# A change to a kernel

A Trainium2 kernel in Tile. Each change is traced through the code before it is run; then its result is given, and at the end why.

## The inputs

From the reference program:

~~~python
D_MODEL = 1024
BATCH = 1
SEQ = 1024
DEPTH = 1
DEC_BATCH = 1
DEC_SEQ = 1024
PAST_LEN = 128
D_MIX = D_MODEL
MLA_HEADS = 4
NOPE_DIM = 128
ROPE_DIM = 64
V_DIM = 128
QK_DIM = NOPE_DIM + ROPE_DIM
Q_LORA = 256
KV_LORA = 128
ROPE_THETA = 10000.0
Q_BLOCK = 128
MLA_WIDTH = MLA_HEADS * V_DIM
FOURIER_WIDTH = D_MIX - MLA_WIDTH
F_GROUPS = 8
F_GROUP_DIM = FOURIER_WIDTH // F_GROUPS
D_IN = Q_LORA + KV_LORA + ROPE_DIM + FOURIER_WIDTH
D_FF = int(math.ceil(8 * D_MODEL / 3 / 256) * 256)
N_MOD = 6
EPS = 1e-6
kernel_name = "hybrid_mla_fnet_adaln_encoder"
_drawn_inputs = setup_inputs
def setup_inputs(seed: int = 0) -> dict:
    key = jax.random.key(seed)
    ks = jax.random.split(key, 24)
    f32 = jnp.float32
    def nrm(k, shape, fan_in, mult=1.0):
        return jax.random.normal(k, shape, f32) * (mult * fan_in ** -0.5)
    def gain(k, shape):
        return 1.0 + 0.05 * jax.random.normal(k, shape, f32)
    return {
        "x_prompt": jax.random.normal(ks[0], (BATCH, SEQ, D_MODEL), f32),
        "x_sample": jax.random.normal(ks[1], (DEC_BATCH, DEC_SEQ, D_MODEL), f32),
        "c_prompt": jax.random.normal(ks[2], (BATCH, D_MODEL), f32),
        "c_sample": jax.random.normal(ks[3], (DEC_BATCH, D_MODEL), f32),
        "w_ada": nrm(ks[4], (DEPTH, D_MODEL, N_MOD * D_MODEL), D_MODEL, 0.5),
        "b_ada": 0.02 * jax.random.normal(ks[5], (DEPTH, N_MOD * D_MODEL), f32),
        "g_mix": gain(ks[6], (DEPTH, D_MODEL)),
        "w_in": nrm(ks[7], (DEPTH, D_MODEL, D_IN), D_MODEL),
        "g_q_lat": gain(ks[8], (DEPTH, Q_LORA)),
        "w_uq": nrm(ks[9], (DEPTH, Q_LORA, MLA_HEADS * QK_DIM), Q_LORA),
        "g_kv_lat": gain(ks[10], (DEPTH, KV_LORA)),
        "w_ukv": nrm(ks[11], (DEPTH, KV_LORA, MLA_HEADS * (NOPE_DIM + V_DIM)), KV_LORA),
        "w_four": nrm(ks[12], (DEPTH, F_GROUPS, F_GROUP_DIM, F_GROUP_DIM), F_GROUP_DIM),
        "w_out": nrm(ks[13], (DEPTH, D_MIX, D_MODEL), D_MIX),
        "g_ffn": gain(ks[14], (DEPTH, D_MODEL)),
        "w_gate": nrm(ks[15], (DEPTH, D_MODEL, D_FF), D_MODEL),
        "w_up": nrm(ks[16], (DEPTH, D_MODEL, D_FF), D_MODEL),
        "w_down": nrm(ks[17], (DEPTH, D_FF, D_MODEL), D_FF),
        "g_final": gain(ks[18], (D_MODEL,)),
    }
def setup_inputs(seed=0):
    import zlib
    import numpy as np
    out = dict(_drawn_inputs(seed))
    spreads = {}
    factors = {'b_ada': 2.799,
     'g_mix': 6.41,
     'g_q_lat': 8.0,
     'w_uq': 3.144,
     'g_kv_lat': 8.0,
     'g_ffn': 3.898}
    for name, (base, spread) in spreads.items():
        noise = np.random.default_rng([zlib.crc32(name.encode()), seed]).standard_normal(out[name].shape)
        drawn = base * np.exp(spread * noise) if base else spread * noise
        out[name] = __import__('jax').numpy.asarray(drawn.astype(out[name].dtype))
    for name, factor in factors.items():
        out[name] = (out[name] * factor).astype(out[name].dtype)
    return out
~~~

## The kernel

This version passes the check below. Parts that the changes do not touch are left out, as marked.

~~~python
import functools
import math
from contextlib import ExitStack
import numpy as np
import concourse.bass as bass
import concourse.tile as tile
from concourse import mybir
from concourse.masks import make_identity
from concourse._compat import with_exitstack
F32 = mybir.dt.float32
F32R = mybir.dt.float32r
BF16 = mybir.dt.bfloat16
# ... lines 13 to 17 left out
P = 128
D = 1024
N = 1024
NC = D // P
HEADS = 4
NOPE = 128
ROPE = 64
VD = 128
QL = 256
KVL = 128
# ... lines 28 to 34 stand in the diff
EPS = 1e-6
SCALE = 1.0 / math.sqrt(NOPE + ROPE)
NCOS = 256
NNYQ = 24
NZC = NCOS + NNYQ
NZS = 256
NCS = NZC + NZS
NTE = 258
NT = 514
@with_exitstack
def hybrid_encoder_kernel(ctx: ExitStack, tc: tile.TileContext, a: dict):
    nc = tc.nc
    here = {}
    def rd(t):
        return t.bitcast(F32)
    def split(hi, lo, src):
        here["a"] = nc.scalar.copy(hi, src).ins
        here["v"] = nc.vector.tensor_tensor(out=lo, in0=src, in1=rd(hi), op=ALU.subtract).ins
    def behind():
        st = ExitStack()
        st.enter_context(tc.issue_after(here["a"]))
        st.enter_context(tc.issue_after(here["v"]))
# ... lines 57 to 61 left out
    const = ctx.enter_context(tc.tile_pool(name="const", bufs=1))
    tiny = ctx.enter_context(tc.tile_pool(name="tiny", bufs=4))
    dram = ctx.enter_context(tc.tile_pool(name="dram", bufs=1, space=DRAM))
    ident = const.tile([P, P], F32, name="ident")
    make_identity(nc, ident)
    identr = const.tile([P, P], F32R, name="identr")
    nc.vector.tensor_copy(identr, ident)
# ... lines 69 to 72 left out
    def rstd(ms, n):
        v = tiny.tile([P, 2], F32, name="rs_v")[:, :n]
        y = tiny.tile([P, 2], F32, name="rs_y")[:, :n]
        w = tiny.tile([P, 2], F32, name="rs_w")[:, :n]
        r = tiny.tile([P, 2], F32, name="rs_r")[:, :n]
        nc.gpsimd.tensor_scalar(out=v, in0=ms, scalar1=EPS, scalar2=None, op0=ALU.add)
        nc.gpsimd.tensor_tensor(out=y, in0=v, in1=mhalf[:, :n], op=ALU.pow)
        nc.gpsimd.tensor_tensor(out=w, in0=y, in1=y, op=ALU.mult)
        nc.gpsimd.tensor_tensor(out=w, in0=w, in1=v, op=ALU.mult)
        nc.gpsimd.tensor_scalar(out=w, in0=w, scalar1=-0.5, scalar2=1.5, op0=ALU.mult, op1=ALU.add)
        here["p"] = nc.gpsimd.tensor_tensor(out=r, in0=w, in1=y, op=ALU.mult).ins
        return r
    s1 = [const.tile([P, NC], F32, name=f"s1_{s}") for s in range(2)]
    sh1 = [const.tile([P, NC], F32, name=f"sh1_{s}") for s in range(2)]
    s2 = [const.tile([P, NC], F32, name=f"s2_{s}") for s in range(2)]
    sh2 = [const.tile([P, NC], F32, name=f"sh2_{s}") for s in range(2)]
# ... lines 89 to 91 left out
    wo_d = dram.tile([P, 4, D], F32, name="wo_d")
    wm_d = [dram.tile([P, 4, D], F32, name=f"wm_d{s}") for s in range(2)]
    wn_d = [dram.tile([NNYQ, D], F32, name=f"wn_d{s}") for s in range(2)]
# ... lines 95 to 97 left out
    fo_d = [dram.tile([N, D], F32, name=f"fo_d{s}") for s in range(2)]
    x2_d = [dram.tile([N, D], F32, name=f"x2_d{s}") for s in range(2)]
    s_d = [dram.tile([7, NF // 2, P, 512], F32, name=f"s_d{s}") for s in range(2)]
    t_d = dram.tile([4, NF // 2, P, 512], F32, name="t_d")
    h2_d = [dram.tile([P, NC, N], F32, name=f"h2_d{s}") for s in range(2)]
    xs = [a["x0"], a["x1"]]
# ... lines 104 to 106 left out
    def add(out, x, y, eng):
        eng.tensor_tensor(out=out, in0=x, in1=y, op=ALU.add)
    def rows(j, u):
        return slice(512 * u + P * j, 512 * u + P * j + P)
    def mod_vecs(mr, bank, bT, gT, bcol, gi, sv, shv):
        pt = bank().rearrange("p (a b) -> p a b", a=4)
        for c in range(4):
            nc.tensor.transpose(pt[:, c, :], mr[:, c * P : (c + 1) * P], ident)
        for s in range(2):
            for j in range(2):
                nc.vector.tensor_tensor(
                    out=shv[s][:, 4 * j : 4 * j + 4], in0=pt[:, :, 32 * j + s],
                    in1=bT[:, bcol + 4 * j : bcol + 4 * j + 4], op=ALU.add)
                nc.vector.tensor_tensor(
                    out=sv[s][:, 4 * j : 4 * j + 4], in0=pt[:, :, 64 + 32 * j + s],
                    in1=bT[:, bcol + 8 + 4 * j : bcol + 12 + 4 * j], op=ALU.add)
            nc.vector.tensor_scalar(out=sv[s], in0=sv[s], scalar1=1.0, scalar2=None, op0=ALU.add)
            nc.vector.tensor_tensor(out=sv[s], in0=sv[s], in1=gT[:, gi, :], op=ALU.mult)
# ... lines 125 to 129 left out
    with ExitStack() as st:
# ... lines 131 to 134 left out
        def bank():
            return pp.tile([P, 512], F32, tag="b", name="bank")
        def xtile():
            return w2.tile([P, D], F32, tag="x", name="xt", bufs=4)
        def stile(name):
            return w.tile([P, 512], F32, tag="sk", name=name, bufs=3)
        wuqT = w.tile([P, HEADS, QL], F32, tag="hh0", name="wuqT")
# ... lines 142 to 168 left out
        def mod_mm(key, c, wt):
            if c == 0:
                mods[key] = bank()
# ... lines 172 to 174 left out
        def mod_row(key):
            mr = stile("modrow")
            nc.vector.tensor_copy(mr, mods.pop(key))
            return mr
        def fold_loads():
            wukT = w.tile([P, HEADS, KVL], F32, tag="lh", name="wukT", bufs=2)
            nc.sync.dma_start(wukT, a["wukT"])
            nc.sync.dma_start(wuqT, a["wuqT"])
            gkvr = w.tile([P, KVL], F32, tag="t1", name="gkvr", bufs=2)
# ... lines 184 to 187 left out
        def fold_q(wukT, gkvr, gq):
            for h in range(HEADS):
                ps = bank().rearrange("p (a b) -> p a b", a=4)
                for c in range(2):
                    nc.tensor.matmul(ps[:, c, :], wuqT[:, h, c * P : (c + 1) * P], wukT[:, h, :], start=True, stop=True)
                    nc.vector.scalar_tensor_tensor(
                        out=wq[:, c, h * P : (h + 1) * P], in0=ps[:, c, :], scalar=gq[:, c : c + 1], in1=gkvr,
                        op0=ALU.mult, op1=ALU.mult)
# ... lines 196 to 198 left out
        def fold_out(h, wo2, wuvT, gq):
            for g in range(2):
                gs = slice(512 * g, 512 * g + 512)
                ps = bank()
                nc.tensor.matmul(ps, wuvT[:, h, :], wo2[:, h % 2, gs], start=True, stop=True)
                so = stile("so")
                nc.vector.tensor_scalar(out=so, in0=ps, scalar1=gq[:, 2:3], scalar2=None, op0=ALU.mult)
                (nc.gpsimd if h < 2 else nc.sync).dma_start(wo_d[:, h, gs], so)
        def fold_pe(wpe, gq):
            for c in range(2):
                nc.vector.tensor_scalar(
                    out=wq[:, c, 512:768], in0=wpe[:, c, :], scalar1=gq[:, c : c + 1], scalar2=None, op0=ALU.mult)
            nc.gpsimd.dma_start(wq_d, wq)
        def small_weights():
            w4 = w.tile([P, 4, 2, GD], F32, tag="gah0", name="w4")
            nc.sync.dma_start(w4, a["w4"])
            for b in range(2):
                pr = slice(64 * b, 64 * b + 64)
                for k, op in enumerate((ALU.add, ALU.subtract)):
# ... lines 218 to 223 left out
        def extras():
# ... lines 225 to 233 left out
            for c in range(NC):
                if c + 1 < NC:
                    nxt = mod_load(c + 1, cols1, wada_tile())
# ... lines 237 to 298 left out
        def norm(k):
            s, j = pairs[k]
            ms = tiny.tile([P, 2], F32, name="ms")
            xt = []
            for u in range(2):
                t = xtile()
                nc.sync.dma_start(t, xs[s][rows(j, u), :])
                jk = w.tile([P, D], BF16, tag="junk", name="junk", bufs=1)
                nc.scalar.activation(jk, t, AF.Square, scale=1.0 / 32.0, accum_out=ms[:, u : u + 1])
                xt.append(t)
            r = rstd(ms, 2)
            for u in range(2):
                nc.vector.tensor_scalar(out=xt[u], in0=xt[u], scalar1=r[:, u : u + 1], scalar2=None, op0=ALU.mult)
            st1["x", k] = xt
        def flip(k, g):
            s, j = pairs[k]
            if g == 0:
                st1["hf", k] = w2.tile([P, NC, 2, P], F32, tag="hf", name="hf", bufs=1)
                st1["hh", k] = w.tile([P, NC, 2, P], F32R, tag=f"hh{k % 2}", name="hh")
                st1["hl", k] = w.tile([P, NC, 2, P], F32R, tag=f"hl{k % 2}", name="hl")
            hf, xt = st1["hf", k], st1["x", k]
            pt = bank().rearrange("p (c u t) -> p c u t", c=2, u=2)
            for c in range(2):
                for u in range(2):
                    cc = 2 * g + c
                    nc.tensor.transpose(pt[:, c, u, :], xt[u][:, cc * P : (cc + 1) * P], ident)
            for c in range(2):
                cc = 2 * g + c
                nc.scalar.activation(hf[:, cc], pt[:, c], AF.Identity, bias=sh1[s][:, cc : cc + 1], scale=s1[s][:, cc : cc + 1])
            gs = slice(2 * g, 2 * g + 2)
            split(st1["hh", k][:, gs], st1["hl", k][:, gs], hf[:, gs])
        def evenodd(k):
            hf = st1.pop(("hf", k))
            eo = []
            for i, op in enumerate((ALU.add, ALU.subtract)):
# ... lines 334 to 336 left out
                for g in range(2):
                    gs = slice(4 * g, 4 * g + 4)
                    nc.gpsimd.tensor_tensor(out=f[:, gs], in0=hf[:, gs, 0, :], in1=hf[:, gs, 1, :], op=op)
                    split(fh[:, gs], fl[:, gs], f[:, gs])
                eo.append((fh, fl))
            st1["eo", k] = eo
        def zproj(k, u):
            s, j = pairs[k]
            hh, hl_ = st1["hh", k], st1["hl", k]
            ti = 4 * u + j
            pz = bank()
            for c in range(NC):
                mm3(pz[:, :DZ], hh[:, c, u, :], hl_[:, c, u, :], wz_h[:, c, :], wz_l[:, c, :], c == 0, c == NC - 1)
            jk = w.tile([P, D], BF16, tag="junk", name="junk", bufs=1)
            mz = tiny.tile([P, 2], F32, name="mz")
            nc.scalar.activation(jk[:, :QL], pz[:, :QL], AF.Square, scale=1.0 / 16.0, accum_out=mz[:, 0:1])
            nc.scalar.activation(jk[:, QL : QL + KVL], pz[:, QL : QL + KVL], AF.Square, scale=1.0 / math.sqrt(KVL),
                                 accum_out=mz[:, 1:2])
            rz = rstd(mz, 2)
            sk = stile("lat")
            kp = pz[:, QL + KVL : DZ]
            t1 = w.tile([P, 2 * ROPE], F32, tag="t1", name="t1", bufs=2)
            nc.vector.tensor_tensor(out=t1[:, :64], in0=kp, in1=ropec[:, ti, :], op=ALU.mult)
            nc.vector.tensor_tensor(out=t1[:, 64:96], in0=kp[:, 32:], in1=ropes[:, ti, :32], op=ALU.mult)
            nc.vector.tensor_tensor(out=t1[:, 96:], in0=kp[:, :32], in1=ropes[:, ti, 32:], op=ALU.mult)
            for d in range(2):
                nc.gpsimd.tensor_tensor(out=sk[:, 384 + 64 * d : 448 + 64 * d], in0=t1[:, :64], in1=t1[:, 64:], op=ALU.add)
            nc.vector.tensor_scalar(out=sk[:, :QL], in0=pz[:, :QL], scalar1=rz[:, 0:1], scalar2=None, op0=ALU.mult)
            nc.vector.tensor_scalar(out=sk[:, QL : QL + KVL], in0=pz[:, QL : QL + KVL], scalar1=rz[:, 1:2],
                                    scalar2=None, op0=ALU.mult)
# ... lines 367 to 371 left out
        def latents(k, u):
            s, j = pairs[k]
            ti = 4 * u + j
            sk = st1.pop(("sk", k, u))
            pl = bank()
            for c in range(4):
                nc.tensor.transpose(pl[:, c * P : (c + 1) * P], sk[:, c * P : (c + 1) * P], ident)
# ... lines 379 to 383 left out
        def fourier_in(k, i):
# ... lines 385 to 387 left out
            pc = bank()
# ... lines 389 to 392 left out
            if i == 1 and j == 0:
                po = bank()
# ... lines 395 to 406 left out
        wuvT = w.tile([P, HEADS, KVL], F32, tag="gah1", name="wuvT")
        nc.sync.dma_start(wuvT, a["wuvT"])
        wo2 = wo_load(0, wide("hf", (P, 2, D)))
        wpe = w.tile([P, 2, HEADS * ROPE], F32, tag="lh", name="wpe", bufs=2)
# ... lines 411 to 431 left out
        mod_vecs(mod_row(0), bank, bT, gT, 0, 0, s1, sh1)
        nc.sync.dma_start(c2, a["c2"])
        wf = []
        for q in range(2):
            wf.append(wada_tile())
# ... lines 437 to 449 left out
        def pair(k):
# ... lines 451 to 455 left out
            next(more, None)
# ... lines 457 to 461 left out
            next(more, None)
            fourier_in(k, 0)
            latents(k, 1)
            next(more, None)
# ... lines 466 to 472 left out
        assert next(more, 1) == 1
        p1b.close()
# ... lines 475 to 477 left out
        def raw_tile(name):
            return wr.tile([P, NT], F32, tag="raw", name=name, bufs=8)
        raws = {}
        for k, n in enumerate((NT, 512)):
            for c in range(4):
                raws[k, c] = raw_tile("raw")
                nc.sync.dma_start(raws[k, c][:, :n], a["tcos" if k == 0 else "tsin"][:, c, :])
        tb[0] = [wr.tile([P, 4, NT], F32R, name=f"tb0{i}") for i in range(2)]
        pair(nk - 1)
# ... lines 487 to 492 stand in the diff
        lat = [(e if s == 0 else lp).tile([P, 2, N], F32R, tag=f"lat{s}{i}", name=f"lat{s}{i}") for i in range(2)]
        ckv = [e.tile([P, 8, KVL], F32R, tag=f"ckv{i}", name=f"ckv{i}", bufs=1) for i in range(2)]
        for i in range(2):
            nc.sync.dma_start(rd(lat[i]), lat_d[s][i][:, 2:4, :])
        for i in range(2):
            nc.sync.dma_start(rd(ckv[i]), ckv_d[s][i])
        S[s] = (lat, ckv)
    def load_q(s, b):
        ql = [e.tile([P, 2, 256], F32R, tag=f"ql{i}", name=f"ql{i}", bufs=2) for i in range(2)]
        for i in range(2):
            nc.sync.dma_start(rd(ql[i]), lat_d[s][i][:, 0:2, 256 * b : 256 * b + 256])
        S["q", s, b] = ql
# ... lines 505 to 521 left out
    with ExitStack() as st:
# ... lines 523 to 526 left out
        def bank2():
            return pp.tile([P, 512], F32, tag="b", name="bank")
        zh, wms = {}, {}
        def zsplit(s):
# ... lines 531 to 533 left out
            for k, src in enumerate((zc[s], zs[s])):
                for c in range(0, 4, 2):
                    split(z[k][0][:, c : c + 2], z[k][1][:, c : c + 2], src[:, c : c + 2])
# ... lines 537 to 540 left out
        def dft(s):
            z, od = zh.pop(s)
# ... lines 543 to 545 left out
            for q in (0, 2, 1):
                m = NNYQ if q == 2 else P
                sl = slice(P * q, P * q + m)
# ... lines 549 to 560 left out
                for o, v in ((slice(0, 256), pe[:m, :256]), (slice(256, 512), po[:m, :256]), (slice(512, 514), pe[:m, 256:NTE])):
                    split(ah[:, o], al[:, o], v)
                if q == 2:
                    nc.vector.tensor_scalar(out=al, in0=al, scalar1=cmask[:m, 1:2], scalar2=None, op0=ALU.mult)
                    nc.vector.scalar_tensor_tensor(out=ny, in0=rd(ah), scalar=cmask[:m, 0:1], in1=al,
                                                   op0=ALU.mult, op1=ALU.add)
            for q in range(2):
                sl = slice(P * q, P * q + P)
# ... lines 569 to 573 left out
        def prep_wm(s):
            wm = [w.tile([P, 4, D], F32R, tag=f"wm{i}", name=f"wm{i}", bufs=1) for i in range(2)]
            wn = w.tile([NNYQ, D], F32R, tag="wn", name="wn", bufs=1)
            for c in range(4):
                for g in range(2):
                    gs = slice(512 * g, 512 * g + 512)
# ... lines 580 to 582 left out
            for g in range(2):
                gs = slice(512 * g, 512 * g + 512)
# ... lines 585 to 589 left out
                nc.vector.tensor_scalar(out=wnr, in0=wnr, scalar1=cmask[:NNYQ, 3:4], scalar2=None, op0=ALU.mult)
                nc.vector.scalar_tensor_tensor(out=wn[:, gs], in0=rd(wnh), scalar=cmask[:NNYQ, 2:3], in1=wnr,
                                               op0=ALU.mult, op1=ALU.add)
            wms[s] = (wm, wn)
        def dc_prep(s, ABn):
# ... lines 595 to 600 left out
            add(cd, cd, ce, nc.vector)
# ... lines 602 to 606 left out
        def fourier_out(s, ABn, j):
            A, B, ny = ABn
            wm, wn = wms[s]
            js = slice(P * j, P * j + P)
            if j == 0:
                dl = dls.pop(s)
            for g in range(2):
                gs = slice(512 * g, 512 * g + 512)
# ... lines 615 to 624 left out
                add(ed[1], ea, pb, nc.vector)
                if j == 0:
                    pn = [bank2() for _ in range(3)]
# ... lines 628 to 631 left out
                    for q, f in enumerate((add, add, sub)):
                        f(ed[1][0:1, :], ed[1][0:1, :], pn[q][0:1, :], nc.vector)
                for u in range(2):
                    nc.sync.dma_start(fo_d[s][rows(j, u), gs], ed[u])
# ... lines 636 to 649 left out
        def mod2(c):
            if c + 3 < NC and c >= 0:
                mod2_load(c + 3)
            if c >= 0:
                if c == 0:
                    chunks["ps"] = bank2()
                wt = chunks.pop(c)
# ... lines 657 to 659 left out
        def mod2_load(c):
            chunks[c] = wa.tile([P, 4, 512], F32, tag="wada2", name="wada2", bufs=4)
            nc.sync.dma_start(chunks[c], a["w_ada"][c * P : (c + 1) * P, 3 * D : 3 * D + 2048].rearrange("p (j n) -> p j n", n=512))
        for c in range(3):
            mod2_load(c)
        for s in range(2):
            for j in (1, 2, 3, 0):
                fourier_out(s, abn, j)
                if j == 1:
                    dc_prep(s, abn)
                if s == 0:
                    n = (1, 2, 3, 0).index(j)
                    mod2(2 * n)
                    mod2(2 * n + 1)
            if s == 0:
                mr = wa.tile([P, 512], F32, name="modrow2")
                nc.vector.tensor_copy(mr, chunks.pop("ps"))
# ... lines 677 to 682 stand in the diff
                wq_h, wq_l, rc, rs = stage3_loads()
    P2.close()
    zpool.close()
    tail = ExitStack()
    tl = tail.enter_context(tc.tile_pool(name="p4", bufs=1, side="right", reuse_waits="tile"))
    tl_ps = tail.enter_context(tc.tile_pool(name="p4_ps", bufs=1, space=PSUM, side="right", reuse_waits="tile"))
    wv = [tl.tile([P, HEADS, D], F32R, tag=f"wv{i}", name=f"wv{i}") for i in range(2)]
    def gbank():
        return tl_ps.tile([P, 512], F32, tag="g", name="gb", bufs=2)
    def tbank(name, dt=F32):
        return tl_ps.tile([P, 4, P], dt, tag="t", name=name, bufs=2)
# ... lines 694 to 701 stand in the diff
        us = slice(u * P, u * P + P)
        gs = slice(512 * g, 512 * g + 512)
# ... lines 704 to 714 stand in the diff
        r = rstd(ms[:, 0:1], 1)
        nc.vector.tensor_scalar(out=xn, in0=x2, scalar1=r[:, 0:1], scalar2=None, op0=ALU.mult)
        S["xn", s, b, u] = xn
    def flip_h(s, b, u):
        r0 = (2 * b + u) * P
        xn = S.pop(("xn", s, b, u))
        for g in range(2):
            ht = tl.tile([P, 4, P], F32, tag="ht", name="ht", bufs=2)
            pt = tbank("pht")
            for c in range(4):
                nc.tensor.transpose(pt[:, c, :], xn[:, (4 * g + c) * P : (4 * g + c + 1) * P], ident)
            for c in range(4):
                cc = 4 * g + c
                nc.scalar.activation(ht[:, c, :], pt[:, c, :], AF.Identity,
                                     bias=sh2[s][:, cc : cc + 1], scale=s2[s][:, cc : cc + 1])
            nc.sync.dma_start(h2_d[s][:, 4 * g : 4 * g + 4, r0 : r0 + P], ht)
    def out_step(s, b, i):
        if i == 0:
            out_load(s, b, 0)
            out_load(s, b, 1)
        if i < 4:
            out_proj(s, b, i // 2, i % 2)
        if i in (1, 3):
            norm2(s, b, i // 2, tl)
        if i in (3, 5):
            flip_h(s, b, i // 4)
    with ExitStack() as st:
# ... lines 742 to 744 left out
        def rope_q(s, b, u):
            ql = S["q", s, b]
            ti = 2 * b + u
            us = slice(u * P, u * P + P)
            pq = gbank()
            for c in range(2):
                mm3(pq[:, :256], ql[0][:, c, us], ql[1][:, c, us], wq_h[:, c, 512:], wq_l[:, c, 512:], c == 0, c == 1)
            pv = pq[:, :256].rearrange("p (h r) -> p h r", h=HEADS)
            t1 = half("qt1").rearrange("p (k h r) -> p k h r", k=2, h=HEADS)
            cb = rc[:, ti : ti + 1, :].broadcast_to([P, HEADS, ROPE])
            sb = rs[:, ti : ti + 1, :].broadcast_to([P, HEADS, ROPE])
# ... lines 756 to 762 stand in the diff
            S["sk", s, b, u] = sk
        def rope_flip(s, b, u):
            sk = S.pop(("sk", s, b, u))
            pt = tbank("pqt", F32R)
            for h in range(HEADS):
                nc.tensor.transpose(pt[:, h, :], sk[:, h, :], identr)
            qp = w.tile([P, HEADS, P], F32R, tag="qp", name="qp", bufs=4)
            nc.scalar.copy(qp, rd(pt))
            S["qp", s, b, u] = qp
        def absorb_q(s, b, h):
            ql = S["q", s, b]
            pq = gbank()
            hs = slice(h * P, h * P + P)
# ... lines 776 to 779 left out
            S["qa", s, b, h] = qa
        def scores(s, b, h, u):
            lat = S[s][0]
            qa, qp = S["qa", s, b, h], S["qp", s, b, u]
            us = slice(u * P, u * P + P)
            ps = pp.tile([P, N], F32, tag="s", name="ps_s", bufs=2)
            for g in range(2):
                gs = slice(512 * g, 512 * g + 512)
# ... lines 788 to 793 left out
            mx = tiny.tile([P, 1], F32, name="mx")
            nb = tiny.tile([P, 1], F32, name="nb")
            sm = tiny.tile([P, 1], F32, name="sm")
            rr = tiny.tile([P, 1], F32, name="rr")
            nc.vector.tensor_reduce(out=mx, in_=ps, axis=AX.X, op=ALU.max)
            nc.vector.tensor_scalar(out=nb, in0=mx, scalar1=-SCALE, scalar2=None, op0=ALU.mult)
            p = w.tile([P, N], F32, tag="p", name="p", bufs=3)
            nc.scalar.activation(p, ps, AF.Exp, bias=nb, scale=SCALE, accum_out=sm)
            nc.vector.reciprocal(rr, sm)
            nc.vector.tensor_scalar(out=p, in0=p, scalar1=rr[:, 0:1], scalar2=None, op0=ALU.mult)
            S["p", s, b, h, u] = p
        def flip_p(s, b, h, u):
            p = S.pop(("p", s, b, h, u))
            if u == 0:
                S["pt", s, b, h] = [w.tile([P, 8, 2, P], F32R, tag=f"pt{k}", name=f"pt{k}", bufs=2) for k in range(2)]
            pth, ptl = S["pt", s, b, h]
            for g in range(2):
                pt = tbank("ppt")
                for c in range(4):
                    nc.tensor.transpose(pt[:, c, :], p[:, (4 * g + c) * P : (4 * g + c + 1) * P], ident)
                split(pth[:, 4 * g : 4 * g + 4, u, :], ptl[:, 4 * g : 4 * g + 4, u, :], pt)
        def values(s, b, h):
# ... lines 816 to 822 stand in the diff
                mm3(po[:, :256], ckv[0][:, c, :], ckv[1][:, c, :], pth[:, c], ptl[:, c], c == 0, c == 7)
            split(o[0][:, h, :], o[1][:, h, :], po[:, :256])
        for u in range(2):
            rope_q(0, 0, u)
        absorb_q(0, 0, 0)
        for u in range(2):
            rope_flip(0, 0, u)
        items = [(s, b, h, u) for s in range(2) for b in range(4) for h in range(HEADS) for u in range(2)]
        nit = len(items)
        def gate_half(s, g):
            S["ga"] = e.tile([P, 512], F32, tag="gah", name="gah")
            nc.sync.dma_start(S["ga"], ga_d[32 * g + s, :].partition_broadcast(P))
        def comb_h(s, c):
            A = e.tile([P, 4, 512], F32, tag="lat00", name="hca")
            B = e.tile([P, 4, 512], F32, tag="lat01", name="hcb")
            for i in range(2):
                nc.sync.dma_start(A[:, 2 * i : 2 * i + 2, :], h2_d[s][:, c + 4 * i, :].rearrange("p (a b) -> p a b", a=2))
            a11, a21, a12, a22 = (A[:, i, :] for i in range(4))
            with tc.issue_after(here["p"]):
                add(B[:, 0, :], a21, a22, nc.gpsimd)
# ... lines 843 to 846 left out
        def wv_load(s, g):
            gs = slice(512 * g, 512 * g + 512)
            for h in range(HEADS):
# ... lines 850 to 856 left out
                nc.gpsimd.tensor_tensor(out=raw, in0=raw, in1=S["ga"], op=ALU.mult)
                if s == 0:
                    split(wv[0][:, h, gs], wv[1][:, h, gs], raw)
                else:
                    S["wv", h, g] = raw
        def wv_split(i):
            h, g = i % 4, i // 4
            gs = slice(512 * g, 512 * g + 512)
            split(wv[0][:, h, gs], wv[1][:, h, gs], S.pop(("wv", h, g)))
        todo = {k: [] for k in range(nit)}
        for g in range(2):
            todo[2 + 3 * g].append(lambda g=g: gate_half(0, g))
            todo[2 + 3 * g].append(lambda g=g: wv_load(0, g))
            todo[34 + g].append(lambda g=g: gate_half(1, g))
            todo[34 + g].append(lambda g=g: wv_load(1, g))
        for i in range(8):
# ... lines 873 to 879 stand in the diff
                nxt = items[k + 8 - k % 8] if k + 8 - k % 8 < nit else None
                i = k % 8
                if nxt is not None:
                    if i == 0:
                        load_q(*nxt[:2])
                    if i == 3 and nxt[1] == 0:
                        load_seq(nxt[0], w)
                    if i in (3, 4):
                        rope_q(*nxt[:2], i - 3)
                    if i in (5, 6):
                        rope_flip(*nxt[:2], i - 5)
                if u == 1 and k + 1 < nit:
                    absorb_q(*items[k + 1][:3])
            if 0 <= k - 1 < nit:
                flip_p(*items[k - 1])
            if 0 <= k - 3 < nit and (k - 3) % 2 == 1:
                values(*items[k - 3][:3])
            m = k - 11
            if 0 <= m < 8 * NOUT:
                out_step(*divmod(m // 8, 4), m % 8)
            for f in todo.get(k, ()):
                f()
    with ExitStack() as st:
# ... lines 903 to 909 stand in the diff
            raw = {}
            def load(i):
                k = HK[i]
                src = h2_d[s][:, HSRC[k][0] : HSRC[k][0] + 4, 512 * HSRC[k][1] : 512 * HSRC[k][1] + 512] \
                    if isinstance(HSRC[k], tuple) else hc_d[s][:, :, HSRC[k], :]
                if HSTAGE[s][i] is None:
                    raw[k] = [val() for _ in range(4)]
                    for c in range(4):
                        nc.sync.dma_start(raw[k][c], src[:, c, :])
                else:
                    t = quad(HSTAGE[s][i])
# ... lines 921 to 929 stand in the diff
                    if HSTAGE[s][i] is None:
                        for cc in range(c, c + n):
                            split(H[k][0][:, cc, :], H[k][1][:, cc, :], raw[k][cc])
                    else:
                        split(H[k][0][:, c : c + n, :], H[k][1][:, c : c + n, :], raw[k][:, c : c + n, :])
# ... lines 935 to 961 stand in the diff
        def bank():
            return pp.tile([P, 512], F32, tag="b", name="bank")
        def val():
            return w5.tile([P, 512], F32, tag="v", name="val", bufs=VALS)
        def hl(v):
            h = w5.tile([P, 512], F32R, tag="wh", name="wh", bufs=8)
            l = w5.tile([P, 512], F32R, tag="wl", name="wl", bufs=8)
            split(h, l, v)
            return h, l
        gf, first_w = None, None
        order = [fi + half * (NF // 2) for fi in range(NF // 2) for half in range(2)]
        pending = []
# ... lines 974 to 982 stand in the diff
                sub(t2, b22, t1, nc.gpsimd)
                sub(t4, b21, t2, nc.gpsimd)
                sub(t3, b22, b12, nc.gpsimd)
                return [b11, t2, b21, t3, t1, t4, b22]
            def comb_h(s, c):
                a11, a21, a12, a22 = (val() for _ in range(4))
                for t, e, u in ((a11, 0, 0), (a21, 0, 1), (a12, 4, 0), (a22, 4, 1)):
                    nc.sync.dma_start(t, h2_d[s][:, c + e, 512 * u : 512 * u + 512])
                sb = val()
                add(a22, a21, a22, nc.gpsimd)
# ... lines 993 to 997 left out
            def down_combos(f):
                wd_ = a["w_down"]
                b1 = w5.tile([P, 2, 512], F32, tag="ga", name="tdb", bufs=1)
                nc.sync.dma_start(b1, wd_[f * P : f * P + P, :].rearrange("p (a b) -> p a b", a=2))
                r2 = slice((f + NF // 2) * P, (f + NF // 2) * P + P)
                b21 = val()
                nc.sync.dma_start(b21, wd_[r2, :512])
                b22 = val()
                nc.sync.dma_start(b22, wd_[r2, 512:])
                t2 = val()
# ... lines 1008 to 1016 left out
            def prod(ps, k, wt, first):
                wh, wl = wt
                for c in range(4):
                    cs = slice(c * P, c * P + P)
# ... lines 1021 to 1023 left out
            def put_s(fi, A):
# ... lines 1025 to 1028 left out
                v1 = val()
                add(v1, a21, a22, nc.gpsimd)
                store_s(4, fi, v1, nc.gpsimd)
                sub(a21, a11, a21, nc.gpsimd)
                store_s(6, fi, a21, nc.gpsimd)
                v2 = val()
                sub(v2, v1, a11, nc.gpsimd)
                store_s(5, fi, v2, nc.gpsimd)
                v4 = val()
                sub(v4, a12, v2, nc.gpsimd)
                store_s(2, fi, v4, nc.gpsimd)
            wts = first_w or [hl(v) for v in combos(0)]
            A = {}
# ... lines 1042 to 1048 stand in the diff
                elif s == 0 and n > 0:
                    down_combos(n // 2)
# ... lines 1051 to 1057 stand in the diff
                step(0, x, 0, True)
                p1 = val()
                nc.scalar.copy(p1, x)
                if pending:
                    with behind():
                        pending.pop(0)()
                step(1, y, 5, True)
                u2 = val()
                add(u2, y, p1, nc.vector)
                step(2, x, 1, False)
                sg = val()
                nc.scalar.activation(sg, x, AF.Silu)
                step(3, y, 6, False)
                u3 = val()
                add(u3, y, p1, nc.vector)
                step(4, z, 4, True)
                add(u3, z, u3, nc.vector)
                step(5, y, 3, False)
                add(p1, y, p1, nc.vector)
                nc.scalar.activation(p1, p1, AF.Silu)
                nc.vector.tensor_tensor(out=u3, in0=p1, in1=u3, op=ALU.mult)
                step(6, z, 2, False)
                add(u2, z, u2, nc.vector)
                nc.vector.tensor_tensor(out=u2, in0=sg, in1=u2, op=ALU.mult)
# ... lines 1082 to 1086 left out
                wts = nxt
            put_s(*late)
            ga = w5.tile([P, D], F32, tag="ga", name="ga2", bufs=1)
            if gf is None:
                gf = w5.tile([P, D], F32, name="gf")
# ... lines 1092 to 1096 left out
            def put_next(f):
                next(prep1, None)
            wd = a["w_down"]
            def bsrc(k, f):
                r1 = slice(f * P, f * P + P)
                r2 = slice((f + NF // 2) * P, (f + NF // 2) * P + P)
                return {0: wd[r1, :512], 1: wd[r2, :512], 2: wd[r2, 512:], 3: t_d[0, f], 4: t_d[1, f], 5: t_d[2, f], 6: t_d[3, f]}[k]
            def prod2(ps, k, first, last, hook=None):
                for f in range(NF // 2):
                    if f % 2 == 0:
                        raw2 = w.tile([P, 2, 2, 512], F32, tag=f"X{f // 2 % 2}", name="draw", bufs=1)
# ... lines 1108 to 1110 left out
                    ah, al = hl(raw[:, 0, :])
                    bh, bl = hl(raw[:, 1, :])
                    for t in range(4):
                        tt = slice(t * P, t * P + P)
                        mm3(ps[t], ah[:, tt], al[:, tt], bh, bl, first and f == 0, last and f == NF // 2 - 1, not first)
                    if hook is not None:
                        hook(f)
            def resid(v, t, g, ps, s=s, ga=ga):
                gs = slice(512 * g[1], 512 * g[1] + 512)
                r0 = 512 * g[0] + P * t
                xr = val()
                nc.sync.dma_start(xr, x2_d[s][r0 : r0 + P, gs])
                nc.vector.tensor_tensor(out=v, in0=(v if ps is None else ps), in1=ga[:, gs], op=ALU.mult)
                add(v, v, xr, nc.gpsimd)
            def rows_out(v0, v1, half, todo_r, gap, s=s, resid=resid):
                ms, rr = {}, {}
                def squares(t):
                    m = tiny.tile([P, 2], F32, name="ms3")
                    mt = tiny.tile([P, 1], F32, name="mt3")
                    jk = val()
                    nc.scalar.activation(jk, v0[t], AF.Square, scale=1.0 / 32.0, accum_out=m[:, 0:1])
                    nc.scalar.activation(jk, v1[t], AF.Square, scale=1.0 / 32.0, accum_out=m[:, 1:2])
                    add(mt, m[:, 0:1], m[:, 1:2], nc.gpsimd)
                    rr[t] = rstd(mt, 1)
                def store(t):
                    r0 = 512 * half + P * t
                    for g, v in enumerate((v0[t], v1[t])):
                        gs = slice(512 * g, 512 * g + 512)
                        nc.vector.scalar_tensor_tensor(out=v, in0=v, scalar=rr[t][:, 0:1], in1=gf[:, gs],
                                                       op0=ALU.mult, op1=ALU.mult)
                        nc.sync.dma_start(ys[s][r0 : r0 + P, gs], v)
# ... lines 1142 to 1149 left out
            X = [bank() for _ in range(4)]
            Y = [bank() for _ in range(4)]
            prod2(X, 0, True, True)
            p1 = [val() for _ in range(4)]
            for t in range(4):
                nc.scalar.copy(p1[t], X[t])
            prod2(Y, 5, True, True, put_next)
            u2 = [val() for _ in range(4)]
            for t in range(4):
                add(u2[t], Y[t], p1[t], nc.vector)
            prod2(X, 1, False, True, put_next)
            c11 = [val() for _ in range(4)]
            for t in range(4):
                resid(c11[t], t, (0, 0), X[t])
            prod2(Y, 6, False, True, put_next)
            u3 = [val() for _ in range(4)]
            for t in range(4):
                add(u3[t], Y[t], p1[t], nc.vector)
            Z = [bank() for _ in range(4)]
            prod2(Z, 4, True, True)
            for t in range(4):
                add(u3[t], Z[t], u3[t], nc.vector)
                resid(u3[t], t, (1, 1), None)
            for _ in prep1:
                pass
            prod2(Y, 3, False, True)
            for t in range(4):
                add(p1[t], Y[t], p1[t], nc.vector)
            steps = rows_out(p1, u3, 1, lambda resid, t, v=p1: resid(v[t], t, (1, 0), None), 2)
            def out_next(f):
                if steps:
                    with behind():
                        steps.pop(0)()
            prod2(Z, 2, False, True, out_next)
            if s == 0:
                first_w = [hl(v) for v in combos(0)]
            for t in range(4):
                add(u2[t], Z[t], u2[t], nc.vector)
# ... lines 1188 to 1197 left out
def _constants():
    slots = _slots()
# ... lines 1200 to 1206 left out
    cc = np.arange(GD)
    ch = np.cos(2 * np.pi * cc[:, None] * l[None, :] / GD) / 256.0
    ch[:, 0] *= 0.5
    sh = np.sin(2 * np.pi * cc[:, None] * l[None, :] / GD) / 256.0
    sh[:, 0] = np.cos(np.pi * cc) / 256.0
# ... lines 1212 to 1233 left out
def _layout(i):
    slots = _slots()
# ... lines 1236 to 1238 left out
    uq = w_uq.reshape(QL, HEADS, NOPE + ROPE)
    ukv = w_ukv.reshape(KVL, HEADS, NOPE + VD)
# ... lines 1241 to 1247 left out
    wgu = np.stack([sq["w_gate"], sq["w_up"]]).reshape(2, NC, P, NF, P).transpose(0, 3, 2, 1, 4)
# ... lines 1249 to 1279 left out
~~~

## The check

Each version is built for the chip and then run in the instruction-level simulator with its race detector on. The run must end, and the outputs must be finite and agree with the reference within bounds. A version can fail by a data race, a semaphore race, a deadlock, NaN or inf, wrong values, a read of memory that it has not written, or a refusal by the build. The simulator fills memory that was never written with NaN and refuses most reads of bytes that still belong to an earlier tile. Tile gives a tile its slot at its first write; tiles of one tag take their slots in the order in which the code first writes them, while other ready work may be reordered; a deadlock over slots is found when the kernel is built. The race detector takes semaphore waits and drains, with what follows from them, as order. Queue order serves between TensorE's matmuls and transposes, except in the row-tile case below; on another engine it does not order a compute instruction's write after an earlier compute instruction's read, whatever the distance. It also counts as data races, when nothing orders them, two engines on one PSUM bank and 32-partition quadrant, reads included; two matmuls from different row tiles of one tiling mode into one bank and quadrant; and two Pool instructions in which different Q7 cores both read or both write the same 16 partitions, the cores being counted from each operand's start partition. A wait on an engine's compute instruction covers its earlier compute instructions. Most reads of SBUF or PSUM bytes last written under another tensor's name are refused, padding included.

## Change 1, to the kernel above

~~~diff
--- before.py
+++ after.py
@@ -28,7 +28,7 @@
 DZ = QL + KVL + ROPE
 G = 8
 GD = 64
-NOUT = 5
+NOUT = 6
 VALS = 18
 FF = 2816
 NF = FF // P
@@ -487,6 +487,11 @@
         for c in range(4):
             split(tb[0][0][:, c, :], tb[0][1][:, c, :], raws[0, c])
     S = {}
+    def add_x(s, b):
+        bs = slice(256 * b, 256 * b + 256)
+        for g in range(2):
+            gs = slice(512 * g, 512 * g + 512)
+            nc.gpsimd.dma_start(fo_d[s][bs, gs], xs[s][bs, gs], accum_op=ALU.add)
     def half(name):
         return e.tile([P, 512], F32, tag="hv", name=name, bufs=2)
     def load_seq(s, lp=None):
@@ -677,6 +682,8 @@
                 abn = dft(1)
                 prep_wm(1)
                 mod_vecs(mr, bank2, bT, gT, 24, 1, s2, sh2)
+                for b in range(4):
+                    add_x(0, b)
                 early.close()
                 E3 = ExitStack()
                 e = E3.enter_context(tc.tile_pool(name="p3e", bufs=1, side="left", reuse_waits="tile"))
@@ -694,8 +701,7 @@
     def out_load(s, b, u):
         r0 = (2 * b + u) * P
         x2 = tl.tile([P, D], F32, tag="x2", name="x2", bufs=2)
-        nc.sync.dma_start(x2, xs[s][r0 : r0 + P, :])
-        nc.gpsimd.dma_start(x2, fo_d[s][r0 : r0 + P, :], accum_op=ALU.add)
+        nc.sync.dma_start(x2, fo_d[s][r0 : r0 + P, :])
         S["x2", s, b, u] = x2
     def out_proj(s, b, u, g):
         o, x2 = S["o", s, b], S["x2", s, b, u]
@@ -704,11 +710,11 @@
         pm = gbank()
         for h in range(HEADS):
             mm3(pm, o[0][:, h, us], o[1][:, h, us], wv[0][:, h, gs], wv[1][:, h, gs], h == 0, h == HEADS - 1)
-        add(x2[:, gs], x2[:, gs], pm, nc.vector)
+        here["v"] = nc.vector.tensor_tensor(out=x2[:, gs], in0=x2[:, gs], in1=pm, op=ALU.add).ins
     def norm2(s, b, u, pool):
         r0 = (2 * b + u) * P
         x2 = S.pop(("x2", s, b, u))
-        nc.sync.dma_start(x2_d[s][r0 : r0 + P, :], x2)
+        (nc.gpsimd if (s, b) == (1, 2) else nc.sync).dma_start(x2_d[s][r0 : r0 + P, :], x2)
         ms = tiny.tile([P, 2], F32, name="ms2")
         xn = pool.tile([P, D], F32, tag="xn", name="xn", bufs=1)
         nc.scalar.activation(xn, x2, AF.Square, scale=1.0 / 32.0, accum_out=ms[:, 0:1])
@@ -756,7 +762,7 @@
             nc.vector.tensor_tensor(out=t1[:, 0], in0=pv, in1=cb, op=ALU.mult)
             nc.vector.tensor_tensor(out=t1[:, 1, :, :32], in0=pv[:, :, 32:], in1=sb[:, :, :32], op=ALU.mult)
             nc.vector.tensor_tensor(out=t1[:, 1, :, 32:], in0=pv[:, :, :32], in1=sb[:, :, 32:], op=ALU.mult)
-            nc.gpsimd.tensor_tensor(out=t1[:, 0], in0=t1[:, 0], in1=t1[:, 1], op=ALU.add)
+            here["p"] = nc.gpsimd.tensor_tensor(out=t1[:, 0], in0=t1[:, 0], in1=t1[:, 1], op=ALU.add).ins
             sk = w.tile([P, HEADS, P], F32R, tag="sk", name="qsk", bufs=2)
             nc.scalar.copy(sk[:, :, :64], t1[:, 0])
             nc.vector.tensor_tensor(out=sk[:, :, 64:], in0=t1[:, 0], in1=rd(sk[:, :, :64]), op=ALU.subtract)
@@ -816,7 +822,7 @@
             ckv = S[s][1]
             pth, ptl = S.pop(("pt", s, b, h))
             if h == 0:
-                S["o", s, b] = [tl.tile([P, HEADS, 256], F32R, tag=f"o{i}", name=f"o{i}", bufs=3) for i in range(2)]
+                S["o", s, b] = [tl.tile([P, HEADS, 256], F32R, tag=f"o{i}", name=f"o{i}b{s}{b}", bufs=3) for i in range(2)]
             o = S["o", s, b]
             po = gbank()
             for c in range(8):
@@ -873,7 +879,15 @@
             todo[39 + i // 2].append(lambda i=i: wv_split(i))
         for c in range(4):
             todo[44 + 4 * c].append(lambda c=c: comb_h(0, c))
+            todo[3 + 2 * c].append(lambda c=c: add_x(1, c))
+        for u in range(2):
+            todo[60 + u].append(lambda u=u: out_load(1, 2, u))
         for k in range(nit + 4):
+            if k >= nit:
+                i = k - nit
+                out_proj(1, 2, i // 2, i % 2)
+                if i == 1:
+                    norm2(1, 2, 0, tl)
             if k < nit:
                 s, b, h, u = items[k]
                 scores(s, b, h, u)
@@ -903,7 +917,7 @@
         w = st.enter_context(tc.tile_pool(name="p5", bufs=1, reuse_waits="tile"))
         HK = (0, 5, 1, 6, 4, 3, 2)
         HSRC = {0: (0, 0), 1: (4, 0), 3: (4, 1), 4: 0, 5: 1, 6: 2, 2: 3}
-        HSTAGE = (("H20", "H21", "H30", "H31", "X0", "X1", "X0"), ("H20", "H21", "H30", "H31", "H30", "H20", None))
+        HSTAGE = (("H20", "H21", "H30", "H31", "X0", "H20", "X0"), ("H20", "H21", "H30", "H31", "H30", "H20", None))
         def quad(tag, dt=F32):
             return w.tile([P, 4, 512], dt, tag=tag, name=tag, bufs=1)
         def prep_h(H, s, n):
@@ -921,9 +935,13 @@
                     for c in (0, 2):
                         nc.sync.dma_start(t[:, c : c + 2, :], src[:, c : c + 2, :])
                     raw[k] = t
-            ahead = 6 if s == 0 else 2
+            ahead = 5 if s == 0 else 2
             for i in range(ahead):
                 load(i)
+                if s == 0 and i == 0:
+                    x3_load()
+            if s == 0:
+                yield
             for i, k in enumerate(HK):
                 H[k] = [quad(f"H{k}{j}", F32R) for j in range(2)]
                 for c in range(0, 4, n):
@@ -935,27 +953,53 @@
                     yield
                 if ahead <= i + 2 < len(HK):
                     load(i + 2)
+        def x3_load():
+            t = quad("X1").rearrange("p a b -> p (a b)")
+            for u in range(2):
+                x2 = t[:, D * u : D * u + D]
+                nc.sync.dma_start(x2, fo_d[1][(6 + u) * P : (7 + u) * P, :])
+                S["x2", 1, 3, u] = x2
+        def norm3(u):
+            x2 = S["x2", 1, 3, u]
+            nc.gpsimd.dma_start(x2_d[1][(6 + u) * P : (7 + u) * P, :], x2)
+            ms = tiny.tile([P, 2], F32, name="ms2")
+            jk = tl.tile([P, HEADS * 256], F32, tag="o0", name="jk", bufs=3)
+            nc.scalar.activation(jk, x2, AF.Square, scale=1.0 / 32.0, accum_out=ms[:, 0:1])
+            r = rstd(ms[:, 0:1], 1)
+            nc.vector.tensor_scalar(out=x2, in0=x2, scalar1=r[:, 0:1], scalar2=None, op0=ALU.mult)
+        def flip2(b, xn, bankf, htf):
+            for g in range(4):
+                pt = bankf().rearrange("p (c u t) -> p c u t", c=2, u=2)
+                for c in range(2):
+                    for u in range(2):
+                        nc.tensor.transpose(pt[:, c, u, :], xn[u][:, (2 * g + c) * P : (2 * g + c + 1) * P], ident)
+                ht = htf().rearrange("p (c t) -> p c t", c=2)
+                for c in range(2):
+                    cc = 2 * g + c
+                    nc.scalar.activation(ht[:, c, :], pt[:, c].rearrange("p u t -> p (u t)"), AF.Identity,
+                                         bias=sh2[1][:, cc : cc + 1], scale=s2[1][:, cc : cc + 1])
+                nc.sync.dma_start(h2_d[1][:, 2 * g : 2 * g + 2, 256 * b : 256 * b + 256], ht)
         H = {}
         xb = tail.enter_context(tc.tile_pool(name="p4x", bufs=1, side="right", reuse_waits="tile"))
         prep = prep_h(H, 0, 2)
-        ops = [(b, i) for b in range(NOUT - 4, 4) for i in range(4)]
-        for n in range(len(ops) + 5):
-            if n < len(ops):
-                b, i = ops[n]
-                if i == 0:
-                    out_load(1, b, 0)
-                    out_load(1, b, 1)
-                out_proj(1, b, i // 2, i % 2)
-                if i % 2:
-                    norm2(1, b, i // 2, xb if i == 3 else tl)
-                next(prep, None)
-                if n % 4 == 0:
+        next(prep)
+        norm2(1, 2, 1, xb)
+        def prep_step(n):
+            with tc.issue_after(here["v"]):
+                for _ in range(n):
                     next(prep, None)
-            m = n - 3
-            if 0 <= m < len(ops) and m % 2:
-                flip_h(1, ops[m][0], ops[m][1] // 2)
-        for _ in prep:
-            pass
+        for n in range(4):
+            out_proj(1, 3, n // 2, n % 2)
+            if n % 2:
+                norm3(n // 2)
+            prep_step(3 if n < 2 else 2)
+            if n == 1:
+                flip2(2, [S.pop(("xn", 1, 2, u)) for u in range(2)], lambda: tbank("pht").rearrange("p a b -> p (a b)"),
+                      lambda: tl.tile([P, 512], F32, tag="ht", name="ht", bufs=2))
+                S["rgu"] = w.tile([P, 2, 1024], F32, tag="H21", name="rgu0", bufs=1)
+                for i in range(2):
+                    nc.sync.dma_start(S["rgu"][:, i, :], a["wgu"][i, 0])
+        tail.close()
         tail.close()
         w5 = st.enter_context(tc.tile_pool(name="p5b", bufs=1, side="right", reuse_waits="tile"))
         pp = st.enter_context(tc.tile_pool(name="p5_ps", bufs=8, space=PSUM, reuse_waits="tile"))
@@ -974,9 +1018,12 @@
         for s in range(2):
             def combos(n):
                 f = order[n]
-                r = w.tile([P, 2, 1024], F32, tag=f"X{n % 2}", name="rgu", bufs=1)
-                for i in range(2):
-                    nc.sync.dma_start(r[:, i, :], a["wgu"][i, f])
+                if "rgu" in S:
+                    r = S.pop("rgu")
+                else:
+                    r = w.tile([P, 2, 1024], F32, tag=f"X{n % 2}", name="rgu", bufs=1)
+                    for i in range(2):
+                        nc.sync.dma_start(r[:, i, :], a["wgu"][i, f])
                 b11, b21, b12, b22 = r[:, 0, :512], r[:, 0, 512:], r[:, 1, :512], r[:, 1, 512:]
                 t1, t2, t3, t4 = val(), val(), val(), val()
                 sub(t1, b12, b11, nc.gpsimd)
@@ -1042,7 +1089,7 @@
             late = None
             for n, f in enumerate(order):
                 cur, nxt = wts, []
-                src = combos(n + 1) if n + 1 < NF else None
+                src = combos(n + 1) if n + 1 < NF and (s, n) != (0, 0) else None
                 if late is not None:
                     put_s(*late)
                     late = None
@@ -1051,7 +1098,14 @@
                     if n % 4 == 1 and n < 20:
                         comb_h(1, n // 4 - 1) if n >= 5 else None
                 def step(j, ps, k, first):
+                    nonlocal src
                     prod(ps, k, cur[j], first)
+                    if s == 0 and n == 0:
+                        next(prep, None)
+                        if j == 2:
+                            flip2(3, [S.pop(("x2", 1, 3, u)) for u in range(2)], bank, val)
+                            src = combos(1)
+                            nxt.extend(hl(src[i]) for i in range(j))
                     if src is not None:
                         nxt.append(hl(src[j]))
                 x, y, z = bank(), bank(), bank()
~~~

### Trace

1. Hunks in order.
- `NOUT` 5 to 6: more `out_step` trips in the attention loop.
- New `add_x`: accumulating Pool DMA of `xs` into `fo_d`; called for s=0 after `mod_vecs`.
- `out_load`: one plain load of `fo_d` into tag `x2` (bufs=2).
- `out_proj` records `here["v"]`; `norm2` stores block (1,2) from the Pool queue; `rope_q` records `here["p"]`.
- `values`: new names for tags `o0`, `o1` (bufs=3).
- `todo`: `add_x(1,c)` at k=3,5,7,9; `out_load(1,2,u)` at k=60,61; `out_proj(1,2,..)` at k=64..67; `norm2(1,2,0,tl)` at k=65.
- `HSTAGE[0][5]` X1 to H20; `ahead` 5; `x3_load` into X1; an extra `yield`.
- New `x3_load`, `norm3` (`jk` on tag `o0`), `flip2`; new tail loop; `rgu0` on tag H21; `tail.close()` twice.
- `combos` takes `S["rgu"]`; `combos(1)` is deferred; `step` advances `prep` and calls `flip2(3,...)`.

2. `add_x`: does the accumulate meet a write or read of `fo_d`? `fourier_out` writes `fo_d[s][rows(j, u), gs]` for all four j before either call: s=0 inside `if s == 0`, s=1 from the attention loop. The Trainium skill, "DMA: Bandwidth & Descriptors", puts accumulation on GpSimd only, which `nc.gpsimd.dma_start` obeys, and demands a wait on the earlier DMA. `fo_d` is a `dram.tile`, so Tile draws that wait. The eight regions per s are disjoint, each added once. All `add_x(1,c)` are traced by k=9, before any load of `fo_d[1]`.

3. `out_step` range. The guard is `0 <= m < 8 * NOUT` with `m = k - 11`. `nit` = 2·4·4·2 = 64, so k runs 0..67 and m reaches 56. With `NOUT = 5`: m 0..39, m//8 = 0..4, blocks (0,0)..(0,3),(1,0); the old tail covered `range(NOUT - 4, 4)` = b 1,2,3. That agrees with the passing code. With `NOUT = 6`: m 0..47, m//8 = 0..5, adding (1,1) at k=51..58. Block (1,2) would be m//8 = 6, which is excluded. So (1,2) is done once, by the new hand-written path.

4. Inputs of (1,1). `values` of item 47, (1,1,3), runs at k=50, before `out_proj` at k=51. `wv_split` runs at k=39..42; (0,3) projects at k=35..38 and (1,0) at k=43..46. Those positions are unchanged.

5. Tag `x2`, two slots. (1,1) loads both at k=51; `norm2` at k=52 and k=54 is their last reader. `out_load(1,2,u)` at k=60,61 finds both released. `out_proj(1,2)` at k=64..67 gives (u,g) = (0,0),(0,1),(1,0),(1,1); `o(1,2)` was finished by `values` of item 55 at k=58. `norm2(1,2,0)` follows both halves of u=0; `norm2(1,2,1,xb)` follows k=67.

6. Tag `xn`. `xn(1,1,1)` in `tl` is popped by `flip_h` at i=5, k=56, so the single slot is free at k=65. `xn(1,2,1)` lies in `xb`. Both are live until `flip2(2,...)`, in different pools.

7. Tag `o0`, three slots. `o(1,2)` is released after k=67; `o(1,3)` is written at k=60..66 and lives to tail trip n=3. `jk` of `norm3(0)` (n=1) and `norm3(1)` (n=3) take freed slots. Size: 1024 fp32 = 4 KiB, equal to [P,4,256]. Each `jk` is only written.

8. `flip2` shapes. `pt` is 512 fp32 as (c,u,t); `ht[:, c, :]` is 256 columns (u t), tokens 256b..256b+255; g = 0..3 covers cc = 0..7. The `ht` tile of 512 fp32 matches the 2 KiB of the tag. Transposes into one bank are all traced before ScalarE reads, and ScalarE may read PSUM. `norm3` stores `x2` to `x2_d`, then scales in place; Tile orders the write after the DMA read.

9. Yield count of `prep_h(H, 0, 2)`. One new yield, then `range(0, 4, n)` gives 2 per key, 14 for 7 keys. `next(prep)` eats the first. `prep_step` eats 3+3+2+2 = 10: keys i=0..4, HK = 0,5,1,6,4. `step` eats 7 more at (s,n) = (0,0): j=0,1 give H[3]; j=2,3 give H[2]; the rest exhaust it. Uses: j=0 H[0], j=1 H[5], j=2 H[1], j=3 H[6], j=4 H[4], j=5 H[3], j=6 H[2]. Every key is split before its `prod`. The splits for i=5 come after `tail.close()`, but use pool `w`, still open. Lines inside the loop head are partly unprinted.

10. Staging slots, bufs=1, order of first writes. `load(i+2)` fires when 5 <= i+2 < 7: `load(5)` after i=3, on resuming at the 9th step (n=3); `load(6)` after i=4, on resuming at j=0.
- H20: raw0, freed after i=0; `load(5)` raw; freed after i=5; then H[2][0]. No cycle.
- H21: raw1 is split at steps 3 and 4 (n=0, n=1); `rgu0` follows at n=1; H[2][1] is first written at j=2. `rgu0` is read by `combos(0)` and by `hl` of `b11`, `b21`, `b22`, all traced in `wts = ...` before the loop. It is released in time.
- H30, H31: raw2, raw3, then H[3] at j=0.
- X0: raw4 (split at n=3), `load(6)` at j=0, split at j=2,3; next user is `combos(2)` at n=1.
- X1: `x3_load`, last read by `flip2(3)` at j=2; `combos(1)` (tag X1) is traced right after it. `load(6)` and the `ht` stores, also on the sync queue, do not depend on its DMA.
No new tag is added, so p5 does not grow; `xb` and `tl` keep their sizes.

11. PSUM at j=2: x, y, z hold 3 of 8 banks, `flip2` asks for 4 more: 7. Each is freed by its activations.

12. Tag `v`, 18 slots. `combos(0)` takes t1..t4, freed by `hl`. At j=2: `p1`, `u2`, four `ht`, four t, then `sg`, `u3`: 12, plus any `pending` work, which is empty on the first trip as printed.

13. Tags `wh`/`wl`, 8 slots. `wts` holds 7. At j=2 the code adds `hl(src[0])`, `hl(src[1])`, then `hl(src[2])`: tiles 8, 9, 10, needing `cur[0]` and `cur[1]` released. `prod` j=0..2 are traced earlier. `nxt` ends with indices 0..6 in order. TensorE's `flip2` transposes depend only on `norm3`; the ScalarE splits wait on the X1 load, which waits on those transposes. The chain runs one way.

14. `combos(0)` for s=1 is called through `first_w` with `S` no longer holding `rgu`, so it loads normally. `h2_d[1]` columns 768..1023 are written at n=0; `comb_h(1,...)` reads from n=5.

15. `prep_step` uses `issue_after(here["v"])`, the `out_proj` add just traced; splits queue behind an earlier instruction that needs only `o`, `wv` and the X1 load, issued right after `load(0)`. `here["p"]` is likewise an earlier Pool instruction. The second `tail.close()` acts on an emptied `ExitStack` and does nothing.

16. Pool neighbours. The new Pool entries are DMA triggers; `rstd` in `norm3` works on full 128-partition operands starting at partition 0, so each core keeps its own 16 partitions. Arithmetic is (fo + x) + pm, the same sum as before.

17. Weighing. No certain fault was found. The riskiest new access is the DRAM-to-DRAM accumulate in `add_x`, closed by `fo_d` being a Tile DRAM tile with `fourier_out` traced first; next is the reuse of X1, closed by `src = combos(1)` following `flip2(3,...)`. A slot deadlock from scheduler reordering remains a residual risk. The forecast is a pass.

Verdict before the run: it passes the check (chance of passing: 66 in 100).

### Result

The version passed the check. It also gave the right result on a Trainium2 chip.

## Why change 1 passed

A near version deadlocked:

~~~text
DeadlockException: Deadlock detected!
Tile rgu_9104 (needed by I-9105, InstDMACopy from kernel.py::1025) is waiting for a slot of tag 'X0' of pool 'p5' (bufs=1); all of that tag's slots are held by X0_8928.
Tile tdb_9424 (needed by I-9425, InstDMACopy from kernel.py::1047) is waiting for a slot of tag 'ga' of pool 'p5b' (bufs=1); all of that tag's slots are held by tdb_9115.
Tile H20_12684 (needed by I-12685, InstDMACopy from kernel.py::934) is waiting for a slot of tag 'H20' (without tag= or offset=, a tile's tag is its name) of pool 'p5' (bufs=1); all of that tag's slots are held by H20_8965.
[cut]
~~~

From that version to this one:

~~~diff
--- before.py
+++ after.py
@@ -490,5 +490,7 @@
     def add_x(s, b):
         bs = slice(256 * b, 256 * b + 256)
-        nc.gpsimd.dma_start(fo_d[s][bs, :], xs[s][bs, :], accum_op=ALU.add)
+        for g in range(2):
+            gs = slice(512 * g, 512 * g + 512)
+            nc.gpsimd.dma_start(fo_d[s][bs, gs], xs[s][bs, gs], accum_op=ALU.add)
     def half(name):
         return e.tile([P, 512], F32, tag="hv", name=name, bufs=2)
@@ -821,5 +823,5 @@
             pth, ptl = S.pop(("pt", s, b, h))
             if h == 0:
-                S["o", s, b] = [tl.tile([P, HEADS, 256], F32R, tag=f"o{i}", name=f"o{i}", bufs=3) for i in range(2)]
+                S["o", s, b] = [tl.tile([P, HEADS, 256], F32R, tag=f"o{i}", name=f"o{i}b{s}{b}", bufs=3) for i in range(2)]
             o = S["o", s, b]
             po = gbank()
@@ -987,5 +989,4 @@
                 for _ in range(n):
                     next(prep, None)
-        rgu0 = None
         for n in range(4):
             out_proj(1, 3, n // 2, n % 2)
@@ -996,7 +997,7 @@
                 flip2(2, [S.pop(("xn", 1, 2, u)) for u in range(2)], lambda: tbank("pht").rearrange("p a b -> p (a b)"),
                       lambda: tl.tile([P, 512], F32, tag="ht", name="ht", bufs=2))
-                rgu0 = w.tile([P, 2, 1024], F32, tag="H21", name="rgu0", bufs=1)
+                S["rgu"] = w.tile([P, 2, 1024], F32, tag="H21", name="rgu0", bufs=1)
                 for i in range(2):
-                    nc.sync.dma_start(rgu0[:, i, :], a["wgu"][i, 0])
+                    nc.sync.dma_start(S["rgu"][:, i, :], a["wgu"][i, 0])
         tail.close()
         tail.close()
@@ -1018,6 +1019,6 @@
             def combos(n):
                 f = order[n]
-                if s == 0 and n == 0:
-                    r = rgu0
+                if "rgu" in S:
+                    r = S.pop("rgu")
                 else:
                     r = w.tile([P, 2, 1024], F32, tag=f"X{n % 2}", name="rgu", bufs=1)
~~~

The tightest place is tag `H21` of pool `p5` (bufs=1). Its one slot holds a staged load, then `rgu0`, then `H[2][1]`, first written at j=2 of trip n=0. From the check's text: a tile gets its slot at its first write; the message shows a tile waiting while the slot is held, here until `rgu0`'s last reader.

`combos(0)` runs twice while `s` is 0: in `wts = first_w or [...]`, and in `if s == 0: first_w = [hl(v) for v in combos(0)]`. The near version's test `s == 0 and n == 0` is true both times, so `rgu0` has readers queued behind s=0 work that needs `H[2][1]`. That is a cycle. `r = S.pop("rgu")` hands `rgu0` out once; the second call loads into `X0`, and `H21` is freed after the first `hl` splits.

The printed message is cut and does not name `H21`. Its waits fit as consequences. `X0_8928` is likely the `load(6)` staging tile, whose `split` cannot write the low half, so `rgu_9104`, likely from `combos(2)`, waits. `H20_8965` is likely `H[2][0]`, blocking the s=1 load `H20_12684`. `tdb_9424` is likely stuck behind the same stall. That change to `combos` alone was not run. A deadlock found at build gives no program for a chip.

The trace in hindsight. Steps 10 and 14 decided it: `rgu0` is read only in `wts = ...`, and the `first_w` call finds `S` without `rgu`. Step 17 put `add_x` first; the near run points to the `H21` slot, which step 17 left unranked. Step 11 is false: "x, y, z hold 3 of 8 banks ... 7". `z` is first written at `step(4, z, 4, True)`, so at j=2 two banks are held and the total is 2 + 4 = 6. The last sentence of step 9 is false: `prep_h` and the head of `for n, f in enumerate(order)` are printed in full between the kernel and the diff, as is the guard `n >= 5` on `comb_h` that step 14 uses. Step 9 rested on left-out lines only for the read of `H[k]` inside `prod`. The successful build settles step 17's doubt about a slot deadlock.

To carry over. When a prefetched tile borrows a bufs=1 tag, list every call that can read it, including later calls of a closure that still see the same loop variable. Check that the last reader does not depend on the next tile of that tag.
